# A change to a kernel

A Trainium2 kernel in Tile. Each change is traced through the code before it is run; then its result is given, and at the end why.

## The inputs

From the reference program:

~~~python
D_MODEL = 1024
BATCH = 1
SEQ = 512
DEPTH = 2
CTX_LEN = 256
GRID_W = 64
FOURIER_WIDTH = D_MODEL // 4
N_FOURIER_HEADS = 4
FOURIER_HEAD_DIM = FOURIER_WIDTH // N_FOURIER_HEADS
V_HEAD_DIM = 64
QK_NOPE_DIM = 64
QK_ROPE_DIM = 32
QK_HEAD_DIM = QK_NOPE_DIM + QK_ROPE_DIM
N_MLA_HEADS = (D_MODEL - FOURIER_WIDTH) // V_HEAD_DIM
MLA_WIDTH = N_MLA_HEADS * V_HEAD_DIM
Q_LORA_RANK = 384
KV_LORA_RANK = 128
MIX_WIDTH = FOURIER_WIDTH + MLA_WIDTH
IN_PROJ_WIDTH = FOURIER_WIDTH + Q_LORA_RANK + KV_LORA_RANK + QK_ROPE_DIM
D_FF = 2816
CONV_WIDTH = 3
ROPE_THETA = 10000.0
NORM_EPS = 1e-6
Q_BLOCK = 128
SOFTMAX_SCALE = QK_HEAD_DIM ** -0.5
N_MOD = 6
kernel_name = "hybrid_fourier_mla_convffn_dit"
_drawn_inputs = setup_inputs
def setup_inputs(seed: int = 0) -> dict:
    key = jax.random.key(seed)
    ks = jax.random.split(key, 24)
    f32 = jnp.float32
    def nrm(k, shape, scale):
        return jax.random.normal(k, shape, f32) * scale
    def gain(k, shape):
        return 1.0 + 0.02 * jax.random.normal(k, shape, f32)
    L, D = DEPTH, D_MODEL
    return {
        "x": jax.random.normal(ks[0], (BATCH, SEQ, D), f32),
        "c": jax.random.normal(ks[1], (BATCH, D), f32),
        "ctx": jax.random.normal(ks[2], (BATCH, CTX_LEN, D), f32),
        "c_ctx": jax.random.normal(ks[3], (D,), f32),
        "w_ada": nrm(ks[4], (L, D, N_MOD * D), 0.5 * D ** -0.5),
        "b_ada": nrm(ks[5], (L, N_MOD * D), 0.02),
        "g_mix": gain(ks[6], (L, D)),
        "w_in": nrm(ks[7], (L, D, IN_PROJ_WIDTH), D ** -0.5),
        "w_fourier": nrm(ks[8], (L, FOURIER_WIDTH, FOURIER_WIDTH), FOURIER_WIDTH ** -0.5),
        "b_fourier": nrm(ks[9], (L, FOURIER_WIDTH), 0.02),
        "g_q_a": gain(ks[10], (L, Q_LORA_RANK)),
        "w_q_b": nrm(ks[11], (L, Q_LORA_RANK, N_MLA_HEADS * QK_HEAD_DIM), Q_LORA_RANK ** -0.5),
        "g_kv_a": gain(ks[12], (L, KV_LORA_RANK)),
        "w_kv_b": nrm(ks[13], (L, KV_LORA_RANK, N_MLA_HEADS * (QK_NOPE_DIM + V_HEAD_DIM)), KV_LORA_RANK ** -0.5),
        "w_out": nrm(ks[14], (L, MIX_WIDTH, D), MIX_WIDTH ** -0.5),
        "g_ffn": gain(ks[15], (L, D)),
        "w_up": nrm(ks[16], (L, D, 2 * D_FF), D ** -0.5),
        "w_dw": nrm(ks[17], (L, CONV_WIDTH, 2 * D_FF), CONV_WIDTH ** -0.5),
        "b_dw": nrm(ks[18], (L, 2 * D_FF), 0.02),
        "w_down": nrm(ks[19], (L, D_FF, D), D_FF ** -0.5),
        "g_final": gain(ks[20], (D,)),
    }
def setup_inputs(seed=0):
    import zlib
    import numpy as np
    out = dict(_drawn_inputs(seed))
    spreads = {}
    factors = {'ctx': 4.223,
     'g_mix': 8.0,
     'b_fourier': 8.0,
     'g_q_a': 8.0,
     'g_kv_a': 8.0,
     'g_ffn': 6.201,
     'b_dw': 6.966,
     'g_final': 2.95}
    for name, (base, spread) in spreads.items():
        noise = np.random.default_rng([zlib.crc32(name.encode()), seed]).standard_normal(out[name].shape)
        drawn = base * np.exp(spread * noise) if base else spread * noise
        out[name] = __import__('jax').numpy.asarray(drawn.astype(out[name].dtype))
    for name, factor in factors.items():
        out[name] = (out[name] * factor).astype(out[name].dtype)
    return out
~~~

## The kernel

This version passes the check below. Parts that the changes do not touch are left out, as marked.

~~~python
from contextlib import ExitStack
import numpy as np
import concourse.bass as bass
from concourse import mybir
from concourse.masks import make_identity
F32 = mybir.dt.float32
F32R = mybir.dt.float32r
AF = mybir.ActivationFunctionType
ALU = mybir.AluOpType
AX = mybir.AxisListType
DRAM = bass.MemoryType.DRAM
PSUM = bass.MemoryType.PSUM
P = 128
D = 1024
KD = D // P
NL, NC, NT = 512, 256, 768
DEPTH = 2
GRID_W = 64
FW = 256
HD = 64
ROPE = 32
QK = 96
NH = 12
NPAIR = NH // 2
QR = 384
D_FF = 2816
NFF = D_FF // P
EPS = 1e-6
SM_SCALE = float(QK ** -0.5)
THETA = 10000.0
LAT = (0, NL)
CTX = (NL, NT)
FULL = (0, NT)
V_BADA, V_GMIX, V_GFFN, V_GQ, V_GKV, V_BF = 0, 48, 56, 64, 67, 68
NVEC = 70
V_DW, V_BDW, NDW = 0, 132, 176
NF = 258
NFC = 130
def f(ap):
    return ap.bitcast(F32)
def bc(ap, n):
    return ap.unsqueeze(len(ap.shape)).to_broadcast(list(ap.shape) + [n])
class Emit:
    def __init__(self, ctx, tc, A):
        self.tc, self.nc, self.A = tc, tc.nc, A
        nc = self.nc
        e = ctx.enter_context
        self.cp = e(tc.tile_pool(name="cp", bufs=1))
        self.sb = e(tc.tile_pool(name="sb", bufs=1))
        self.ps = e(tc.tile_pool(name="ps", bufs=1, space=PSUM))
        self.dr = e(tc.tile_pool(name="dr", bufs=1, space=DRAM))
        self.uid = 0
    NB = 2
    def nm(self, s):
        self.uid += 1
        return f"{s}_{self.uid}"
    SLOTS = {"H": 16, "x": 8, "q": 8, "k": 8, "v": 6, "p": 9, "qs": 2, "wr": 3, "wh": 4, "wl": 4}
    def t(self, tag, dt=F32, shape=None):
        return self.sb.tile(shape or [P, NT], dt, name=self.nm(tag), tag=tag, bufs=self.SLOTS[tag])
    def big(self):
        return self.ps.tile([P, 1024], F32, name=self.nm("big"), tag="big", bufs=2)
    def sm(self):
        return self.ps.tile([P, 512], F32, name=self.nm("sm"), tag="sm", bufs=4)
    def weight(self, src, nk, m=P, heng="act", leng="dve", tags=("wh", "wl")):
        nc = self.nc
        raw = self.t("wr", F32, [P, nk, m])
        nc.sync.dma_start(out=raw, in_=src)
        step = max(1, 512 // m)
        parts = []
        for i, k0 in enumerate(range(0, nk, step)):
            k1 = min(nk, k0 + step)
            wh = self.t(tags[0], F32R, [P, k1 - k0, m])
            wl = self.t(tags[1], F32R, [P, k1 - k0, m])
            pick = lambda e: e if isinstance(e, str) else e[i % len(e)]
            self.split(wh, wl, raw[:, k0:k1, :], pick(heng), pick(leng))
            parts.append((wh, wl))
        return [(parts[k // step][0][:, k % step, :], parts[k // step][1][:, k % step, :]) for k in range(nk)]
    def split(self, h, l, x, heng="act", leng="dve"):
        nc = self.nc
        if heng == "act":
            nc.scalar.copy(out=h, in_=x)
        elif heng == "dve":
            nc.vector.tensor_copy(out=h, in_=x)
        else:
            nc.gpsimd.tensor_scalar(out=h, in0=x, scalar1=1.0, scalar2=1.0, op0=ALU.mult, op1=ALU.mult)
        eng = nc.vector if leng == "dve" else nc.gpsimd
        eng.tensor_tensor(out=l, in0=x, in1=f(h), op=ALU.subtract)
    def mm3(self, out, w, x, start, stop):
        mm = self.nc.tensor.matmul
        (wh, wl), (xh, xl) = w, x
        mm(out, wh, xh, start=start, stop=False)
        mm(out, wh, xl, start=False, stop=False)
        mm(out, wl, xh, start=False, stop=stop)
    def consts(self):
        nc, A = self.nc, self.A
        cp = self.cp
        self.cc = cp.tile([P, KD, 2], F32, name="cc")
        nc.sync.dma_start(out=self.cc, in_=A["c2"])
        self.sc = cp.tile([P, KD, 32], F32, name="sc")
        nc.vector.memset(self.sc, 0.0)
        nc.scalar.activation(out=self.sc[:, :, 0:2], in_=self.cc, func=AF.Silu)
        self.vec = []
        self.mod = []
        self.A1 = []
        self.A2 = []
        self.gq = []
        for l in range(DEPTH):
            self.vec.append(cp.tile([P, NVEC], F32, name=f"vec{l}"))
            self.mod.append(cp.tile([P, 48, 2], F32, name=f"mod{l}"))
            self.A1.append(cp.tile([P, KD, 2], F32, name=f"a1_{l}"))
            self.A2.append(cp.tile([P, KD, 2], F32, name=f"a2_{l}"))
            self.gq.append(cp.tile([P, 3], F32, name=f"gq{l}"))
        nc.sync.dma_start(out=self.vec[0], in_=A["vec"][0])
        self.ident = cp.tile([P, P], F32, name="ident")
        make_identity(nc, self.ident)
        self.ones = cp.tile([P, P], F32, name="ones")
        nc.vector.memset(self.ones, 1.0)
    def late_consts(self):
        nc, A, cp = self.nc, self.A, self.cp
        self.rope = cp.tile([P, 2, NL], F32, name="rope")
        self.tc.keep_in_program_order(nc.sync.dma_start(out=self.rope, in_=A["rope"]))
        nc.sync.dma_start(out=self.vec[1], in_=A["vec"][1])
        self.gfin = cp.tile([P, KD], F32, name="gfin")
        nc.sync.dma_start(out=self.gfin, in_=A["g_final"])
        for l in range(DEPTH):
            nc.vector.tensor_scalar(out=self.gq[l], in0=self.vec[l][:, V_GQ:V_GQ + 3], scalar1=SM_SCALE, scalar2=None, op0=ALU.mult)
    def ada(self, l, ch, tags):
        nc = self.nc
        ws = []
        for k in range(KD):
            w = self.t(tags[k % (len(tags) - 1)], F32, [P, 512])
            nc.sync.dma_start(out=w, in_=self.A["w_ada"][l, ch, k])
            ws.append(w)
        def run():
            acc = self.sm()
            for k in range(KD):
                g = k % 4
                nc.tensor.matmul(acc[32 * g:32 * g + 32, :], self.sc[:, k, :], ws[k], start=k < 4, stop=k >= 4)
            r = self.t(tags[-1], F32, [P, 512])
            nc.scalar.copy(out=r, in_=acc)
            return lambda: fin(r)
        def fin(r):
            tp = self.sm()
            for q in range(4):
                nc.tensor.transpose(out=tp[:, q * P:(q + 1) * P], in_=r[:, q * P:(q + 1) * P], identity=self.ident)
            c0 = 4 * ch
            m = self.mod[l][:, c0:c0 + 4, :]
            view = tp.rearrange("p (q j s) -> p q s j", q=4, j=4)[:, :, 0:2, :]
            nc.vector.tensor_reduce(out=m, in_=view, axis=AX.X, op=ALU.add)
# ... lines 150 to 154 left out
            else:
                return
            nc.vector.scalar_tensor_tensor(out=a[:, o:o + w, :], in0=m[:, :w, :], scalar=1.0, in1=bc(self.vec[l][:, v + o:v + o + w], 2), op0=ALU.add, op1=ALU.mult)
        return run
    def ada_rows(self):
        nc, A = self.nc, self.A
        cut = NT
        tiles = [(0, c) for c in range(40, 48)] + [(1, c) for c in range(48)]
        groups = [tiles[i:i + 3] for i in range(0, len(tiles), 3)]
        hold = {}
        def start():
            c0, c1, rest = (self.t("p") for _ in range(3))
            for s, c in enumerate((c0, c1)):
                nc.sync.dma_start(out=c, in_=A["c_row"][s:s + 1, :cut].to_broadcast([P, cut]))
                nc.sync.dma_start(out=rest[:, 256 * s:256 * s + 256], in_=A["c_row"][s:s + 1, cut:].to_broadcast([P, D - cut]))
            for c in (c0, c1, rest[:, :512]):
                nc.scalar.activation(out=c[:, :], in_=c[:, :], func=AF.Silu)
            hold["c"] = [(c0, rest[:, 0:256]), (c1, rest[:, 256:512])]
        def load(gi):
            n = len(groups[gi])
            ws = [self.t("p") for _ in range(n)]
            tail = self.t("p", F32, [P, 3, D - cut])
            nc.sync.dma_start(out=tail[:, :n, :], in_=A["w_ada_t"][gi, :, :n, cut:])
            for j in range(n):
                nc.sync.dma_start(out=ws[j], in_=A["w_ada_t"][gi, :, j, :cut])
            hold["w"] = [(ws[j], tail[:, j, :]) for j in range(n)]
        def dots(gi):
            n = len(groups[gi])
            part = self.sb.tile([P, 2, 3, 2], F32, name=self.nm("part"), tag="part", bufs=2)
            ws = hold.pop("w")
            junk = self.t("p")
            for j in range(n):
                l, c = groups[gi][j]
                for s in range(1 if l == 1 and c >= 16 else 2):
                    for q in range(2):
                        w = ws[j][q]
                        dot = nc.vector.scalar_tensor_tensor(out=junk[:, :w.shape[-1]], in0=w, scalar=1.0, in1=hold["c"][s][q], op0=ALU.mult, op1=ALU.mult, accum_out=part[:, q, j, s:s + 1])
                        self.tc.keep_in_program_order(dot)
            i = 0
            while i < n:
                l, c = groups[gi][i]
                both = not (l == 1 and c >= 16)
                m = len([g for g in groups[gi][i:] if g[0] == l and (not (l == 1 and g[1] >= 16)) == both])
                e = 2 if both else 1
                mod = self.mod[l][:, c:c + m, :e]
                nc.vector.tensor_tensor(out=mod, in0=part[:, 0, i:i + m, :e], in1=part[:, 1, i:i + m, :e], op=ALU.add)
                nc.vector.tensor_tensor(out=mod, in0=mod, in1=bc(self.vec[l][:, V_BADA + c:V_BADA + c + m], e), op=ALU.add)
                i += m
        def job(i):
            if i == 0:
                start()
            if i > 0:
                dots(i - 1)
            if i < len(groups):
                load(i)
            else:
                for a, c, v, e in ((self.A1[1], 8, V_GMIX, 2), (self.A2[1], 32, V_GFFN, 1)):
                    nc.vector.scalar_tensor_tensor(out=a[:, :, :e], in0=self.mod[1][:, c:c + KD, :e], scalar=1.0, in1=bc(self.vec[1][:, v:v + KD], e), op0=ALU.add, op1=ALU.mult)
        return [lambda i=i: job(i) for i in range(len(groups) + 1)]
    def stat_begin(self, cnt):
        return {"acc": None, "n": 0, "cnt": cnt}
    def sq_add(self, st, xk):
        nc = self.nc
# ... lines 218 to 223 left out
            nc.vector.scalar_tensor_tensor(out=sq, in0=st["acc"], scalar=eps, in1=sq, op0=ALU.add, op1=ALU.add)
            st["acc"] = sq
        else:
            nc.vector.tensor_tensor(out=st["acc"], in0=st["acc"], in1=sq, op=ALU.add)
        st["n"] += 1
    def stat_end(self, st):
        nc = self.nc
        acc, cnt = st["acc"], st["cnt"]
        n = acc.shape[-1]
        if st["n"] == 1:
            nc.vector.tensor_scalar(out=acc, in0=acc, scalar1=EPS * cnt / P, scalar2=None, op0=ALU.add)
        s = self.sm()[:, :n]
        nc.tensor.matmul(s, self.ones, acc, start=True, stop=True)
        y = self.t("p")[:, :n]
        u = self.t("p")[:, :n]
        nc.scalar.activation(out=y, in_=s, func=AF.Ln, scale=1.0 / cnt)
        nc.scalar.activation(out=y, in_=y, func=AF.Exp, scale=-0.5)
        nc.scalar.activation(out=u, in_=y, func=AF.Square)
        nc.vector.scalar_tensor_tensor(out=u, in0=s, scalar=-0.5 / cnt, in1=u, op0=ALU.mult, op1=ALU.mult)
        nc.vector.scalar_tensor_tensor(out=y, in0=u, scalar=1.5, in1=y, op0=ALU.add, op1=ALU.mult)
        return y
    def norm_apply(self, x, rstd, seg, a, b, s, H, keep=False):
        nc = self.nc
        lo, hi = seg
        n = hi - lo
        for k in range(KD):
            v = self.t("qs")[:, :n]
            nc.vector.scalar_tensor_tensor(out=v, in0=x[k][:, lo:hi], scalar=a[:, k, s:s + 1], in1=rstd, op0=ALU.mult, op1=ALU.mult)
            h, l = H[k]
            nc.scalar.activation(out=h[:, lo:hi], in_=v, func=AF.Identity, bias=b[:, k, s:s + 1])
            nc.vector.scalar_tensor_tensor(out=l[:, lo:hi], in0=v, scalar=b[:, k, s:s + 1], in1=f(h)[:, lo:hi], op0=ALU.add, op1=ALU.subtract)
            if keep:
                nc.gpsimd.tensor_scalar(out=x[k][:, lo:hi], in0=v, scalar1=1.0, scalar2=b[:, k, s:s + 1], op0=ALU.mult, op1=ALU.add)
    def affine(self, x, k0, k1, s, seg, H):
        nc = self.nc
        lo, hi = seg
        for k in range(k0, k1):
            h, l = H[k]
            c = 4 * (k // 2) + 2 + k % 2
            a, b = self.A1[0][:, k, s:s + 1], self.mod[0][:, c, s:s + 1]
            xk = x[k][:, lo:hi]
            nc.scalar.activation(out=h[:, lo:hi], in_=xk, func=AF.Identity, scale=a, bias=b)
            eng = nc.vector if k % 2 == 0 else nc.gpsimd
            eng.tensor_scalar(out=xk, in0=xk, scalar1=a, scalar2=b, op0=ALU.mult, op1=ALU.add)
            nc.vector.tensor_tensor(out=l[:, lo:hi], in0=xk, in1=f(h)[:, lo:hi], op=ALU.subtract)
    def norm_x(self, x, seg):
        lo, hi = seg
        st = self.stat_begin(D)
        for k in range(KD):
            self.sq_add(st, x[k][:, lo:hi])
        return self.stat_end(st)
    def hl(self, tag):
        return self.t(tag, F32R), self.t(tag, F32R)
    def xs(self, p, lo, hi):
        return p[0][:, lo:hi], p[1][:, lo:hi]
    def group(self, names, l):
        accs = {}
        for n in names:
            segs = [LAT] if l == 1 and n[0] in "qf" else [LAT, CTX]
            if n not in ("q1", "f0") or len(names) == 2:
                b = self.big()
                accs[n] = [(b[:, lo:hi], lo, hi) for lo, hi in segs], [(b[:, :segs[-1][1]], 0, segs[-1][1])]
            else:
                pc = [(self.sm()[:, :hi - lo], lo, hi) for lo, hi in segs]
                accs[n] = pc, pc
        return accs
    def feed(self, accs, ws, H, ks, segs=(LAT, CTX)):
        for k in ks:
            for n in accs:
                for acc, lo, hi in accs[n][0]:
                    if (lo, hi) in segs:
                        self.mm3(acc, ws[n][k], self.xs(H[k], lo, hi), k == 0, k == KD - 1)
# ... lines 296 to 345 left out
        for lo, hi in segs:
# ... lines 347 to 356 left out
    def rot(self, raw):
        nc = self.nc
        sh = self.t("p")
        nc.vector.stream_shuffle(out=sh[:, :NL], in_=raw[:, :NL], mask=[(i + 16) % 32 for i in range(32)])
        nc.vector.tensor_tensor(out=sh[:, :NL], in0=sh[:, :NL], in1=self.rope[:, 1, :], op=ALU.mult)
        nc.gpsimd.tensor_tensor(out=raw[:, :NL], in0=raw[:, :NL], in1=self.rope[:, 0, :], op=ALU.mult)
        nc.vector.tensor_tensor(out=raw[:, :NL], in0=raw[:, :NL], in1=sh[:, :NL], op=ALU.add)
    def dft_c(self):
        raw, h, l = self.t("qs", F32, [P, 256]), self.t("v", F32R, [P, 256]), self.t("v", F32R, [P, 256])
        self.nc.sync.dma_start(out=raw, in_=self.A["dft_c"])
        self.split(h, l, raw)
        return h, l
    def dft_tabs(self, s, th, tl):
        src = self.A["dft_x"] if s else self.A["dft_l"]
        n, half = src.shape[0], src.shape[-1]
        tabs = []
        for i in range(n):
            raw = self.t("qs", F32, [P, 2, half])
            self.nc.sync.dma_start(out=raw, in_=src[i])
            h, l = self.t(th, F32R, [P, 2, half]), self.t(tl, F32R, [P, 2, half])
            self.split(h, l, raw)
            tabs.append((h, l))
        return tabs
    def fourier(self, l, o, segs, mix):
# ... lines 381 to 384 left out
        for lo, hi in segs:
# ... lines 386 to 389 left out
            AB = []
# ... lines 391 to 423 left out
    def attention(self, l, o, segs, mix, fillers):
# ... lines 425 to 427 left out
        K = {}
# ... lines 429 to 434 left out
        Q = {}
        def fresh(c):
            K[c], Q[c] = self.hl("k"), self.hl("q")
            r = slice(64, 128) if c % 2 == 0 else slice(0, 64)
            for dst, src in zip(K[c], krs):
                nc.gpsimd.tensor_scalar(out=dst[r, :], in0=f(src)[r, :], scalar1=1.0, scalar2=1.0, op0=ALU.mult, op1=ALU.mult)
            if c:
                r = slice(rope_at[c] ^ 32, (rope_at[c] ^ 32) + 32)
                o = rope_at[c]
                zero = self.ident[r, o:o + 32].unsqueeze(1).to_broadcast([32, nq // 32, 32])
                for dst in Q[c]:
                    nc.gpsimd.tensor_scalar(out=dst[r, :nq].rearrange("p (a b) -> p a b", b=32), in0=zero, scalar1=1.0, scalar2=1.0, op0=ALU.mult, op1=ALU.mult)
        def heads(w, xin, dst, cuts):
            for lo, hi in cuts:
                acc = self.sm()[:, :hi - lo]
                for k in range(len(xin)):
                    self.mm3(acc, w[k], self.xs(xin[k], lo, hi), k == 0, k == len(xin) - 1)
                for j in range(2):
                    h, lw = dst[j]
                    r = slice(64 * j, 64 * j + 64)
                    nc.scalar.copy(out=h[r, lo:hi], in_=acc[r])
                    nc.vector.tensor_tensor(out=lw[r, lo:hi], in0=acc[r], in1=f(h)[r, lo:hi], op=ALU.subtract)
# ... lines 457 to 476 left out
        def scores(p, qt):
            q0 = qt * P
            Pn = []
            k0, nk = (0, NT) if q0 < NL else (NL, NC)
            for j in range(2):
                c = 2 * (p % 2) + j
                r = rows[c]
                (kh, kl), (qh, ql) = K[c], Q[c]
                if nk == NT:
                    b = self.big()
                    ranges = ((0, 512), (512, 768))
                else:
                    b = self.sm()
                    ranges = ((0, 256),)
                for lo, hi in ranges:
                    self.mm3(b[:, lo:hi], (qh[r, q0:q0 + P], ql[r, q0:q0 + P]), (kh[r, k0 + lo:k0 + hi], kl[r, k0 + lo:k0 + hi]), True, True)
                st = self.sb.tile([P, 4], F32, name=self.nm("st"), tag="st", bufs=6)
                nc.vector.tensor_reduce(out=st[:, 0:1], in_=b[:, :nk], axis=AX.X, op=ALU.max, negate=True)
                e = self.t("p")
                nc.scalar.activation(out=e[:, :nk], in_=b[:, :nk], func=AF.Exp, bias=st[:, 0:1], accum_out=st[:, 1:2])
                nc.vector.reciprocal(out=st[:, 2:3], in_=st[:, 1:2])
                nc.gpsimd.tensor_scalar(out=e[:, :nk], in0=e[:, :nk], scalar1=st[:, 2:3], scalar2=1.0, op0=ALU.mult, op1=ALU.mult)
                Pn.append(e)
            return p, qt, Pn, k0 // P, nk // P
        PT = {}
        def av(u):
# ... lines 503 to 507 left out
            for j in range(2):
                for g, i0 in enumerate(range(0, nt, 3)):
                    n = min(nt, i0 + 3) - i0
                    tp = self.sm()[:, :n * P].rearrange("p (i q) -> p i q", q=P)
                    for i in range(n):
                        nc.tensor.transpose(out=tp[:, i, :], in_=Pn[j][:, (i0 + i) * P:(i0 + i + 1) * P], identity=self.ident)
                    eng = nc.scalar.copy if g == 0 else nc.vector.tensor_copy
                    eng(out=PT[j][g][:, :n, c:c + P], in_=tp)
            if c == 0:
                return
            acc = self.sm()[:, :2 * P]
            for i in range(nt):
                for j in range(2):
                    hd = (2 * p + j) * HD
                    nc.tensor.matmul(acc[64 * j:64 * j + 64], V[t0 + i][:, hd:hd + HD], PT[j][i // 3][:, i % 3, :], start=i == 0, stop=i == nt - 1)
            h, lw = mix[2 + p]
            q = slice((qt - 1) * P, (qt + 1) * P)
            nc.scalar.copy(out=h[:, q], in_=acc)
            nc.vector.tensor_tensor(out=lw[:, q], in0=acc, in1=f(h)[:, q], op=ALU.subtract)
        project(0)
        ahead = [scores(0, qt) for qt in range(1)]
        self.fourier(l, o, segs, mix)
        wv = [self.weight(A["w_v"][l, i], 1, 384)[0] for i in range(2)]
        V = []
        for tt in range(NT // P):
            v = self.t("v")
            for i in range(2):
                acc = self.sm()[:, :384]
                self.mm3(acc, self.xs(ckv, tt * P, tt * P + P), wv[i], True, True)
                (nc.scalar.copy if i == 0 else nc.vector.tensor_copy)(out=v[:, i * 384:i * 384 + 384], in_=acc)
            V.append(v)
        pend = []
        nqt = nq // P
        for p in range(NPAIR):
            mix[2 + p] = self.hl("H")
            for qt in range(nqt):
                u = ahead.pop(0) if ahead else scores(p, qt)
                if qt == 1 and p + 1 < NPAIR:
                    project(p + 1)
                if len(pend) >= 2:
                    av(pend.pop(0))
                pend.append(u)
                if fillers:
                    fillers.pop(0)()
        while pend:
            av(pend.pop(0))
    def load_x(self, segs, srcs):
        x = [self.t("x") for _ in range(KD)]
        for k in range(KD):
            for (lo, hi), src in zip(segs, srcs):
                self.nc.sync.dma_start(out=x[k][:, lo:hi], in_=src[:, k, :])
        return x
    def ln_exp(self):
        self.tc.keep_in_program_order(self.nc.scalar.preload_act_table_set("natural_log_exp_and_others"))
    def strm(self, lo):
        return 0 if lo < NL else 1
    def project_x(self, load, nk, src, gate, x, segs, done, tick=lambda m: None, stagger=False):
        nc = self.nc
        st = [self.stat_begin(D) for _ in segs] if done else None
        nb = self.NB
        order = [(m, (0, 1)) for m in range(nb)]
        order += [(m, (0,)) for m in range(nb, 8)] + [(m, (1,)) for m in range(7, nb - 1, -1)]
        if not done:
            order = [(m, tuple(range(len(segs)))) for m in range(KD)]
        ws = {}
        late = []
        def flush():
            while late:
                s, xm = late.pop(0)
                self.sq_add(st[s], xm)
                if st[s]["n"] == KD:
                    done(s, self.stat_end(st[s]))
        if stagger:
            order = order[2:]
            accs = {}
            for m in range(2):
                ws[m] = load(m, ("wh", "wl"))
                for s, (lo, hi) in enumerate(segs):
                    acc = accs[m, s] = self.sm()[:, :hi - lo]
                    for k in range(nk - 1):
                        self.mm3(acc, ws[m][k], self.xs(src(k), lo, hi), k == 0, False)
            for m in range(2):
                for s, (lo, hi) in enumerate(segs):
                    self.mm3(accs[m, s], ws[m][nk - 1], self.xs(src(nk - 1), lo, hi), False, True)
                    xm = x[m][:, lo:hi]
                    c = self.strm(lo)
                    nc.vector.scalar_tensor_tensor(out=xm, in0=accs[m, s], scalar=gate[:, m, c:c + 1], in1=xm, op0=ALU.mult, op1=ALU.add)
                tick(m)
        for m, ss in order:
            if m not in ws:
                ws = {**{a: b for a, b in ws.items() if a == m - 1}, m: load(m, ("v", "v") if done and m < 6 and ss == (1,) and m % 2 else ("wh", "wl"))}
            wide = self.big() if m == 0 and done else None
            for s in ss:
                lo, hi = segs[s]
                acc = wide[:, lo:hi] if wide is not None else self.sm()[:, :hi - lo]
                for k in range(nk):
                    self.mm3(acc, ws[m][k], self.xs(src(k), lo, hi), k == 0, k == nk - 1)
                xm = x[m][:, lo:hi]
                c = self.strm(lo)
                nc.vector.scalar_tensor_tensor(out=xm, in0=acc, scalar=gate[:, m, c:c + 1], in1=xm, op0=ALU.mult, op1=ALU.add)
                if done:
                    flush()
                    late.append((s, xm))
            tick(m)
        flush()
    def w_out(self, l, mix, x, segs, done):
        load = lambda m, tags: self.weight(self.A["w_out"][l, m], KD, leng=("dve", "pool"), tags=tags)
        self.project_x(load, KD, lambda k: mix[k], self.mod[l][:, 16:24, :], x, segs, done)
    def pre_up(self, l):
        return {i: [self.weight(self.A["w_up"][l, i, gv], KD, heng="pool", leng="pool", tags=("q", "k")) for gv in range(2)] for i in range(1 if l == 0 else 2)}
    def ffn_first(self, l, x, H, fillers, pre, done, xs_dr):
        nc, A = self.nc, self.A
        vec = self.sb.tile([P, NDW], F32, name=self.nm("dw"), tag="dw", bufs=1)
        nc.sync.dma_start(out=vec, in_=A["dw"][l])
        gt = self.mod[l][:, 40:48, :]
        segs = (LAT, CTX)
        HF = NT // 2
        G, dram = {}, {}
        resident = range(16, NFF)
        def dw(gv, i, t):
            ft = gv * NFF + i
            return vec[:, V_DW + t * 44 + ft:V_DW + t * 44 + ft + 1]
        def bdw(gv, i):
            ft = gv * NFF + i
            return vec[:, V_BDW + ft:V_BDW + ft + 1]
        def gated(i, ys):
            nc.vector.tensor_tensor(out=ys[1], in0=ys[0], in1=ys[1], op=ALU.mult)
            if i in resident:
                G[i] = (self.t("q", F32R), self.t("k", F32R))
                self.split(*G[i], ys[1])
            else:
                dram[i] = self.dr.tile([P, NT], F32, name=self.nm("g"))
                nc.sync.dma_start(out=dram[i], in_=ys[1])
        def up(i):
            ws = pre.get(i) or [self.weight(A["w_up"][l, i, gv], KD) for gv in range(2)]
            bs = []
            for gv in range(2):
                if i % 2 == 0:
                    b = self.big()
                    bs.append([b[:, lo:hi] for lo, hi in segs])
                else:
                    bs.append([self.sm()[:, :hi - lo] for lo, hi in segs])
            for s, sg in enumerate(segs):
                for k in range(KD):
                    for gv in range(2):
                        self.mm3(bs[gv][s], ws[gv][k], self.xs(H[k], *sg), k == 0, k == KD - 1)
            ys = []
            for gv in range(2):
# ... lines 656 to 665 left out
        H = [H[k] for k in range(KD)]
        half = lambda t, c: [(h[:, c * HF:c * HF + HF], lw[:, c * HF:c * HF + HF]) for h, lw in t]
        B = {"11": half(H[:4], 0), "21": half(H[4:], 0), "22": half(H[4:], 1), "T1": half(H[:4], 1), "T2": [], "T3": [], "T4": []}
        first = []
        def combos():
            for j in range(4):
# ... lines 672 to 678 left out
                nc.vector.tensor_tensor(out=t4, in0=t2, in1=b21, op=ALU.add)
                first.append(t1)
                for n, src, tag, leng in (("T2", t2, "x", "dve"), ("T3", t3, "x", "pool"), ("T4", t4, "qk"[j % 2], "dve")):
                    o = self.t(tag, F32R, [P, 2, HF])
                    self.split(o[:, 0, :], o[:, 1, :], src, leng=leng)
                    B[n].append((o[:, 0, :], o[:, 1, :]))
        def combos_last():
            for (h, lw), src in zip(B["T1"], first):
                self.split(h, lw, src)
        def sums(i):
            gate, val = (self.t("wr", F32, [P, 2, 4 * P]) for _ in range(2))
            for gv, raw in enumerate((gate, val)):
                nc.sync.dma_start(out=raw, in_=A["w_up"][l, i, gv].rearrange("p (a k) m -> p a (k m)", a=2))
            a11, a12, a21, a22 = gate[:, 0, :], gate[:, 1, :], val[:, 0, :], val[:, 1, :]
            add = lambda o, a, b: nc.gpsimd.tensor_tensor(out=o, in0=a, in1=b, op=ALU.add)
            s1, s2 = (self.t("qs", F32, [P, 4 * P]) for _ in range(2))
            W = {}
            def sp(n, src, leng):
                wh, wl = self.t("wh", F32R, [P, 4 * P]), self.t("wl", F32R, [P, 4 * P])
                self.split(wh, wl, src, leng=leng)
                W[n] = [(wh[:, j * P:j * P + P], wl[:, j * P:j * P + P]) for j in range(4)]
            add(s1, a21, a22)
            sp("11", a11, "dve")
            add(s2, s1, a11)
            sp("s2", s2, "pool")
            sp("12", a12, "dve")
            add(a21, a21, a11)
            sp("s3", a21, "pool")
            add(a12, a12, s2)
            sp("s1", s1, "pool")
            sp("22", a22, "pool")
            sp("s4", a12, "pool")
            return W
        def up7(i):
            W = sums(i)
            us = [self.t("v") for _ in range(2)]
            u11, u12, u21, u22 = (us[g][:, c * HF:c * HF + HF] for g in range(2) for c in range(2))
            v, wide = nc.vector, []
            def prod(a, b):
                if a in ("s1", "22"):
                    if not wide:
                        t = self.big()
                        wide.extend((t[:, 512:512 + HF], t[:, :HF]))
                    acc = wide.pop()
                else:
                    acc = self.sm()[:, :HF]
                for j in range(4):
                    self.mm3(acc, W[a][j], B[b][j], j == 0, j == 3)
                return acc
            nc.scalar.copy(out=u11, in_=prod("11", "11"))
            v.tensor_tensor(out=u12, in0=prod("s2", "T2"), in1=u11, op=ALU.add)
            v.tensor_tensor(out=u11, in0=prod("12", "21"), in1=u11, op=ALU.add)
            v.tensor_tensor(out=u21, in0=prod("s3", "T3"), in1=u12, op=ALU.add)
            p5 = prod("s1", "T1")
            v.scalar_tensor_tensor(out=u22, in0=p5, scalar=-1.0, in1=u21, op0=ALU.mult, op1=ALU.subtract)
            v.tensor_tensor(out=u12, in0=p5, in1=u12, op=ALU.add)
            v.tensor_tensor(out=u21, in0=prod("22", "T4"), in1=u21, op=ALU.subtract)
            v.tensor_tensor(out=u12, in0=prod("s4", "22"), in1=u12, op=ALU.add)
            ys = []
            for gv in range(2):
                u, y = us[gv], self.t("v")
                nc.scalar.activation(out=y[:, 1:NT], in_=u[:, 0:NT - 1], func=AF.Identity, bias=bdw(gv, i), scale=dw(gv, i, 0))
                nc.scalar.copy(out=y[:, 0:NL + 1:NL], in_=bdw(gv, i).to_broadcast([P, 2]))
                v.scalar_tensor_tensor(out=y, in0=u, scalar=dw(gv, i, 1), in1=y, op0=ALU.mult, op1=ALU.add)
                v.memset(u[:, NL:NL + 1], 0.0)
                v.scalar_tensor_tensor(out=y[:, 0:NT - 1], in0=u[:, 1:NT], scalar=dw(gv, i, 2), in1=y[:, 0:NT - 1], op0=ALU.mult, op1=ALU.add)
                if gv == 0:
                    nc.scalar.activation(out=y, in_=y, func=AF.Silu)
                ys.append(y)
            gated(i, ys)
        def down(g0, g1, last, stagger=False):
            load = lambda m, tags: self.weight(A["w_down"][l, m, :, g0:g1, :], g1 - g0, leng=("dve", "pool") if last else "pool", tags=tags)
            self.project_x(load, g1 - g0, lambda k: G[g0 + k], gt, x, segs, done if last else None, lambda m: tick(m % 8 < 7 and not last), stagger)
        def tick(due):
            if due and fillers:
                fillers.pop(0)()
        up(0)
        combos()
        up(1)
        combos_last()
        for i in range(2, NFF):
            up7(i)
            tick(i in (4, 6, 8, 10, 12, 14, 16, 18, 20))
        x[:] = [self.t("x") for _ in range(KD)]
        for k in range(KD):
            nc.sync.dma_start(out=x[k], in_=xs_dr[:, k, :])
        def fetch(ids, th, tl):
            for i in ids:
                raw = self.t("v")
                nc.sync.dma_start(out=raw, in_=dram[i])
                G[i] = (self.t(th, F32R), self.t(tl, F32R))
                self.split(*G[i], raw, leng="pool")
        fetch(range(0, 8), "H", "H")
        down(16, NFF, False, True)
        fetch(range(8, 16), "q", "k")
        down(0, 8, False)
        while fillers:
            fillers.pop(0)()
        self.ln_exp()
        down(8, 16, True)
    def ffn(self, l, x, H, segs, fillers, pre, done):
        nc = self.nc
        vec = self.sb.tile([P, NDW], F32, name=self.nm("dw"), tag="dw", bufs=1)
        nc.sync.dma_start(out=vec, in_=self.A["dw"][l])
        gt = self.mod[l][:, 40:48, :]
        streams = [LAT, CTX] if segs[-1][1] == NT else [LAT]
        nt = segs[-1][1]
        G = {}
        groups = [(0, 7), (7, 14), (14, 22)]
        def up(i, pre):
            ys, bs = [], []
            ws = pre or [self.weight(self.A["w_up"][l, i, gv], KD) for gv in range(2)]
            for gv in range(2):
                if i % 2 == 0:
                    b = self.big()
                    bs.append({s: b[:, s[0]:s[1]] for s in streams})
                else:
                    bs.append({s: self.sm()[:, :s[1] - s[0]] for s in streams})
            loops = [(gv, k) for k in range(KD) for gv in range(2)] if i == 0 else [(gv, k) for gv in range(2) for k in range(KD)]
            def mms(gv, k, sg):
                s = streams[self.strm(sg[0])]
                self.mm3(bs[gv][s][:, sg[0] - s[0]:sg[1] - s[0]], ws[gv][k], self.xs(H[k], *sg), k == 0, k == KD - 1)
            if pre:
                for sg in segs:
# ... lines 803 to 809 left out
            for gv in range(2):
                ft = gv * NFF + i
                y = self.t("v")
                dw = lambda t: vec[:, V_DW + t * 44 + ft:V_DW + t * 44 + ft + 1]
                for s in streams:
                    s0, s1 = s
# ... lines 816 to 828 left out
        def down(g0, g1, last):
            load = lambda m, tags: self.weight(self.A["w_down"][l, m, :, g0:g1, :], g1 - g0, leng=("dve", "pool") if last else "dve", tags=tags)
            self.project_x(load, g1 - g0, lambda k: G[g0 + k], gt, x, segs if last or len(streams) == 2 else [LAT], done if last else None, lambda m: tick(m in (2, 5)))
        def tick(due):
            if due and fillers:
                fillers.pop(0)()
        nxt = 0
        for gi, (g0, g1) in enumerate(groups):
            lastg = gi == len(groups) - 1
            while nxt < min(NFF, g1 + (0 if lastg else 1)):
                up(nxt, pre.get(nxt))
                nxt += 1
                tick(nxt % 4)
            if lastg:
                while fillers:
                    fillers.pop(0)()
                self.ln_exp()
                down(g0, g1, True)
                return
            down(g0, g1, False)
    def program(self):
        nc, A = self.nc, self.A
        self.consts()
        x = [self.t("x") for _ in range(KD)]
        idx = {"kv": 0, "q0": 1, "q1": 2, "q2": 3}
        def begin(s, seg, src):
            lo, hi = seg
            for k in range(KD):
                nc.sync.dma_start(out=x[k][:, lo:hi], in_=src[:, k, :])
            rstd = self.norm_x(x, seg)
            for k in range(KD):
                eng = nc.gpsimd if k % 4 == 3 else nc.vector
                eng.tensor_tensor(out=x[k][:, lo:hi], in0=x[k][:, lo:hi], in1=rstd, op=ALU.mult)
        self.ln_exp()
        begin(0, LAT, A["xT"])
        H = [self.hl("H") for _ in range(KD)]
        first = ("kv", "q0")
        runs = [self.ada(0, 0, "qkv")]
        pre = {n: self.weight(A["w_in"][0, idx[n]], KD, leng="pool") for n in first}
        runs.append(self.ada(0, 1, "qkv"))
        begun = self.group(first, 0)
        for i in range(2):
            ks = range(2 * i, 2 * i + 2)
# ... lines 872 to 888 left out
        self.late_consts()
        spill = None
        for l in range(DEPTH):
            first = l == 0
            segs = [LAT, CTX] if first else [LAT]
            fl = self.ada_jobs(0, range(4, 8), "qkq") if first else []
            o = self.w_in(l, H, pre, fl, begun if first else {})
            while fl:
                fl.pop(0)()
            mix = {m: self.hl("H") for m in range(2)}
            fl = self.ada_jobs(0, range(8, 10), "HH") if first else []
            self.attention(l, o, segs, mix, fl)
            x = self.load_x(segs, [A["xT"], A["ctxT"]] if first else [spill])
            fsegs = segs if first else [(0, 256), (256, 512)]
            pre = self.pre_up(l)
            xs_dr = self.dr.tile([P, KD, NT], F32, name="xs_dr") if first else None
            def normed(s, rstd):
                if first:
                    lo, hi = fsegs[s]
                    for k in range(KD):
                        nc.sync.dma_start(out=xs_dr[:, k, lo:hi], in_=x[k][:, lo:hi])
                self.norm_apply(x, rstd, fsegs[s], self.A2[l], self.mod[l][:, 24:32, :], s if first else 0, mix, first)
            self.w_out(l, mix, x, fsegs, normed)
            nxt = {}
            def next_layer(s, rstd):
                if s == 0:
                    nxt["H"] = [self.hl("H") for _ in range(KD)]
                self.norm_apply(x, rstd, fsegs[s], self.A1[1], self.mod[1][:, 0:8, :], s, nxt["H"])
                if s == 0:
                    nxt["spill"] = self.dr.tile([P, KD, NL], F32, name="spill")
                    for k in range(KD):
                        nc.sync.dma_start(out=nxt["spill"][:, k, :], in_=x[k][:, :NL])
            def final(s, rstd):
                lo, hi = fsegs[s]
                for k in range(0, KD, 2):
                    y = self.t("p")[:, :2 * (hi - lo)].rearrange("p (j n) -> p j n", j=2)
                    for j in range(2):
                        nc.vector.scalar_tensor_tensor(out=y[:, j, :], in0=x[k + j][:, lo:hi], scalar=self.gfin[:, k + j:k + j + 1], in1=rstd, op0=ALU.mult, op1=ALU.mult)
                    nc.sync.dma_start(out=A["out"][:, k:k + 2, lo:hi], in_=y)
            fl = self.ada_rows() if first else []
            if first:
                self.ffn_first(l, x, mix, fl, pre, next_layer, xs_dr)
            else:
                self.ffn(l, x, mix, fsegs, fl, pre, final)
            if first:
                H, pre, spill = nxt["H"], {}, nxt["spill"]
    def ada_jobs(self, l, chunks, tags):
        hold = {}
        def job(c):
            fin = hold.pop("fin", None)
            if fin:
                fin()
            run = hold.pop("run", None)
            if run:
                hold["fin"] = run()
            if c is not None:
                hold["run"] = self.ada(l, c, tags)
        return [lambda c=c: job(c) for c in list(chunks) + [None, None]]
def dft_tables(n):
    half = n // 2 + 2
    i = np.arange(n)[:, None] * np.arange(half)[None, :]
    ang = 2.0 * np.pi * (i % n) / n
    sc = 1.0 / np.sqrt(n)
    t = np.stack([np.cos(ang) * sc, np.sin(ang) * sc], axis=1)
    t[:, :, n // 2 + 1:] = 0.0
    return t.astype(np.float32).reshape(n // P, P, 2, half)
def shape_constants():
    k = np.arange(HD)
    ang = 2.0 * np.pi * ((k[:, None] * k[None, :]) % HD) / HD
    c = np.zeros((P, 256), np.float64)
    for g in range(2):
# ... lines 960 to 966 left out
    q = np.tile(np.arange(GRID_W, dtype=np.float32), rows)
    a = np.concatenate([r[:, None] * inv, q[:, None] * inv], axis=-1).astype(np.float32)
    cos, sin = np.cos(a.astype(np.float64)).T, np.sin(a.astype(np.float64)).T
    rope = np.stack([np.concatenate([cos, cos]), np.concatenate([-sin, sin])], axis=1)
    rope = np.tile(rope, (4, 1, 1)).astype(np.float32)
# ... lines 972 to 977 left out
def mtiles(w, k):
    n = w.shape[-1] // P
    return w.reshape(DEPTH, k, P, n, P).transpose(0, 3, 2, 1, 4)
def feat(v):
    return v.reshape(-1, P).T
def layout(i):
# ... lines 984 to 993 left out
    a["w_ada_t"] = cols.reshape(D, -1, 3, P).transpose(1, 3, 2, 0)
    a["c_row"] = np.concatenate([i["c"], i["c_ctx"][None]], axis=0)
    order = [perm + list(range(2 * KD, 48)), list(range(48))]
    a["vec"] = np.stack([np.concatenate([
        feat(i["b_ada"][l])[:, order[l]], feat(i["g_mix"][l]), feat(i["g_ffn"][l]), feat(i["g_q_a"][l]),
        feat(i["g_kv_a"][l]), feat(i["b_fourier"][l])], axis=1) for l in range(DEPTH)])
    a["dw"] = np.stack([np.concatenate([feat(i["w_dw"][l]), feat(i["b_dw"][l])], axis=1) for l in range(DEPTH)])
# ... lines 1001 to 1003 left out
    q = i["w_q_b"].reshape(DEPTH, QR, NH, QK)
    order = [4 * g + h for g in range(NH // 4) for h in (3, 1, 0, 2)]
    q = np.concatenate([q[..., :64].reshape(DEPTH, QR, 768), q[:, :, order, 64:].reshape(DEPTH, QR, 384)], axis=-1)
    a["w_q"] = mtiles(q, 3)
    kv = i["w_kv_b"].reshape(DEPTH, P, NH, 128)
    a["w_k"] = kv[..., :64].reshape(DEPTH, P, NPAIR, P).transpose(0, 2, 1, 3)
    a["w_v"] = kv[..., 64:].reshape(DEPTH, P, 2, 384).transpose(0, 2, 1, 3)
    a["w_four"] = mtiles(i["w_fourier"], 2)
    a["w_out"] = mtiles(i["w_out"], KD)
    a["w_up"] = mtiles(i["w_up"], KD).reshape(DEPTH, 2, NFF, P, KD, P).transpose(0, 2, 1, 3, 4, 5)
    a["w_down"] = mtiles(i["w_down"], NFF)
    a["g_final"] = feat(i["g_final"])
    return {k: np.ascontiguousarray(v) for k, v in a.items()}
def kernel(**inputs):
# ... lines 1018 to 1020 left out
    arrays = layout(inputs)
    nc = bacc.Bacc("TRN2", target_bir_lowering=False, num_devices=1)
    A = {}
    for name, v in arrays.items():
        A[name] = nc.dram_tensor(f"in_{name}", v.shape, mybir.dt.from_np(v.dtype), kind="ExternalInput").ap()
    A["out"] = nc.dram_tensor("out_0", (P, KD, NL), F32, kind="ExternalOutput").ap()
    with tile.TileContext(nc, schedule_with_timeline_sim=True) as tc, ExitStack() as ctx:
        Emit(ctx, tc, A).program()
    r = run_bass_kernel_spmd(nc, [{f"in_{k}": v for k, v in arrays.items()}], core_ids=[0])
# ... lines 1030 to 1032 left out
~~~

## The check

Each version is built for the chip and then run in the instruction-level simulator with its race detector on. The run must end, and the outputs must be finite and agree with the reference within bounds. A version can fail by a data race, a semaphore race, a deadlock, NaN or inf, wrong values, a read of memory that it has not written, or a refusal by the build. The simulator fills memory that was never written with NaN and refuses most reads of bytes that still belong to an earlier tile. Tile gives a tile its slot at its first write; tiles of one tag take their slots in the order in which the code first writes them, while other ready work may be reordered; a deadlock over slots is found when the kernel is built. The race detector takes semaphore waits and drains, with what follows from them, as order. Queue order serves between TensorE's matmuls and transposes, except in the row-tile case below; on another engine it does not order a compute instruction's write after an earlier compute instruction's read, whatever the distance. It also counts as data races, when nothing orders them, two engines on one PSUM bank and 32-partition quadrant, reads included; two matmuls from different row tiles of one tiling mode into one bank and quadrant; and two Pool instructions in which different Q7 cores both read or both write the same 16 partitions, the cores being counted from each operand's start partition. A wait on an engine's compute instruction covers its earlier compute instructions. Most reads of SBUF or PSUM bytes last written under another tensor's name are refused, padding included.

## Change 1, to the kernel above

~~~diff
--- before.py
+++ after.py
@@ -170,10 +170,12 @@
             for c in (c0, c1, rest[:, :512]):
                 nc.scalar.activation(out=c[:, :], in_=c[:, :], func=AF.Silu)
             hold["c"] = [(c0, rest[:, 0:256]), (c1, rest[:, 256:512])]
+        early = 5
         def load(gi):
             n = len(groups[gi])
-            ws = [self.t("p") for _ in range(n)]
-            tail = self.t("p", F32, [P, 3, D - cut])
+            tags = "kqkq" if gi < early else "pppp"
+            ws = [self.t(tags[j]) for j in range(n)]
+            tail = self.t(tags[3], F32, [P, 3, D - cut])
             nc.sync.dma_start(out=tail[:, :n, :], in_=A["w_ada_t"][gi, :, :n, cut:])
             for j in range(n):
                 nc.sync.dma_start(out=ws[j], in_=A["w_ada_t"][gi, :, j, :cut])
@@ -182,7 +184,7 @@
             n = len(groups[gi])
             part = self.sb.tile([P, 2, 3, 2], F32, name=self.nm("part"), tag="part", bufs=2)
             ws = hold.pop("w")
-            junk = self.t("p")
+            junk = self.t("q" if gi < early else "p")
             for j in range(n):
                 l, c = groups[gi][j]
                 for s in range(1 if l == 1 and c >= 16 else 2):
@@ -578,17 +580,19 @@
                 if st[s]["n"] == KD:
                     done(s, self.stat_end(st[s]))
         if stagger:
-            order = order[2:]
+            order = order[3:]
             accs = {}
-            for m in range(2):
+            for m in range(3):
                 ws[m] = load(m, ("wh", "wl"))
+                wide = self.big() if m == 0 else None
                 for s, (lo, hi) in enumerate(segs):
-                    acc = accs[m, s] = self.sm()[:, :hi - lo]
-                    for k in range(nk - 1):
+                    acc = accs[m, s] = self.sm()[:, :hi - lo] if m else wide[:, lo:hi]
+                    for k in range(4):
                         self.mm3(acc, ws[m][k], self.xs(src(k), lo, hi), k == 0, False)
-            for m in range(2):
+            for m in range(3):
                 for s, (lo, hi) in enumerate(segs):
-                    self.mm3(accs[m, s], ws[m][nk - 1], self.xs(src(nk - 1), lo, hi), False, True)
+                    for k in range(4, nk):
+                        self.mm3(accs[m, s], ws[m][k], self.xs(src(k), lo, hi), False, k == nk - 1)
                     xm = x[m][:, lo:hi]
                     c = self.strm(lo)
                     nc.vector.scalar_tensor_tensor(out=xm, in0=accs[m, s], scalar=gate[:, m, c:c + 1], in1=xm, op0=ALU.mult, op1=ALU.add)
@@ -610,9 +614,9 @@
                     late.append((s, xm))
             tick(m)
         flush()
-    def w_out(self, l, mix, x, segs, done):
+    def w_out(self, l, mix, x, segs, done, tick):
         load = lambda m, tags: self.weight(self.A["w_out"][l, m], KD, leng=("dve", "pool"), tags=tags)
-        self.project_x(load, KD, lambda k: mix[k], self.mod[l][:, 16:24, :], x, segs, done)
+        self.project_x(load, KD, lambda k: mix[k], self.mod[l][:, 16:24, :], x, segs, done, tick)
     def pre_up(self, l):
         return {i: [self.weight(self.A["w_up"][l, i, gv], KD, heng="pool", leng="pool", tags=("q", "k")) for gv in range(2)] for i in range(1 if l == 0 else 2)}
     def ffn_first(self, l, x, H, fillers, pre, done, xs_dr):
@@ -700,8 +704,8 @@
             add(s1, a21, a22)
             sp("11", a11, "dve")
             add(s2, s1, a11)
+            sp("12", a12, "dve")
             sp("s2", s2, "pool")
-            sp("12", a12, "dve")
             add(a21, a21, a11)
             sp("s3", a21, "pool")
             add(a12, a12, s2)
@@ -726,8 +730,9 @@
                     self.mm3(acc, W[a][j], B[b][j], j == 0, j == 3)
                 return acc
             nc.scalar.copy(out=u11, in_=prod("11", "11"))
+            p2 = prod("12", "21")
             v.tensor_tensor(out=u12, in0=prod("s2", "T2"), in1=u11, op=ALU.add)
-            v.tensor_tensor(out=u11, in0=prod("12", "21"), in1=u11, op=ALU.add)
+            v.tensor_tensor(out=u11, in0=p2, in1=u11, op=ALU.add)
             v.tensor_tensor(out=u21, in0=prod("s3", "T3"), in1=u12, op=ALU.add)
             p5 = prod("s1", "T1")
             v.scalar_tensor_tensor(out=u22, in0=p5, scalar=-1.0, in1=u21, op0=ALU.mult, op1=ALU.subtract)
@@ -758,7 +763,7 @@
         combos_last()
         for i in range(2, NFF):
             up7(i)
-            tick(i in (4, 6, 8, 10, 12, 14, 16, 18, 20))
+            tick(i in (5, 8, 11, 14, 17, 20))
         x[:] = [self.t("x") for _ in range(KD)]
         for k in range(KD):
             nc.sync.dma_start(out=x[k], in_=xs_dr[:, k, :])
@@ -908,7 +913,9 @@
                     for k in range(KD):
                         nc.sync.dma_start(out=xs_dr[:, k, lo:hi], in_=x[k][:, lo:hi])
                 self.norm_apply(x, rstd, fsegs[s], self.A2[l], self.mod[l][:, 24:32, :], s if first else 0, mix, first)
-            self.w_out(l, mix, x, fsegs, normed)
+            fl = self.ada_rows() if first else []
+            ticks = iter(range(99))
+            self.w_out(l, mix, x, fsegs, normed, lambda m: fl.pop(0)() if first and next(ticks) < 5 else None)
             nxt = {}
             def next_layer(s, rstd):
                 if s == 0:
@@ -925,7 +932,6 @@
                     for j in range(2):
                         nc.vector.scalar_tensor_tensor(out=y[:, j, :], in0=x[k + j][:, lo:hi], scalar=self.gfin[:, k + j:k + j + 1], in1=rstd, op0=ALU.mult, op1=ALU.mult)
                     nc.sync.dma_start(out=A["out"][:, k:k + 2, lo:hi], in_=y)
-            fl = self.ada_rows() if first else []
             if first:
                 self.ffn_first(l, x, mix, fl, pre, next_layer, xs_dr)
             else:
~~~

### Trace

1. Hunks in order.
- a. `load`: groups 0 to 4 take `ws` from tags k, q, k and `tail` from q instead of p.
- b. `dots`: `junk` from q for groups 0 to 4.
- c. `project_x` stagger: three m instead of two, a `big` tile for m=0, k split into 0..3 and 4..nk-1. Touches wh, wl, wr, sm, big.
- d. `w_out` gains `tick`.
- e. `sums`: `sp("12")` moves before `sp("s2")`.
- f. `up7`: `prod("12","21")` is issued before `prod("s2","T2")` and read later.
- g. Filler ticks in the `up7` loop drop from nine to six.
- h. `ada_rows()` is created before `w_out`; five jobs run inside it.
- i. The old creation is removed.

2. Hunk c, accumulation. Only `down(16, NFF, False, True)` staggers: nk=6, done=None, order is m=0..7 with both segments, and `order[3:]` leaves m=3..7. `start` is at k=0, `stop` at k=5. `wide[:, 0:512]` is bank 0 and `wide[:, 512:768]` bank 1, so each open group has its own bank. m=1,2 take four sm tiles, equal to `bufs=4`. Could a fifth sm be wanted before a release? `tick` runs only `ada_rows` jobs, which use no PSUM, and m=3 comes after the gate reads. The PSUM count fits exactly.

3. Hunk c, weight slots. `SLOTS` gives `"wh": 4, "wl": 4`. In `weight`, `step = max(1, 512 // m)` = 4, and `range(0, 6, 4)` = 0, 4, so each load makes two wh tiles: part a (k 0..3) and part b (k 4,5). Write order within wh:
- 1: m0a, 2: m0b, 3: m1a, 4: m1b, 5: m2a, 6: m2b.

Old code held two m, four tiles. TensorE program order is now:
- P0: m0 k0..3 (reads m0a), P1: m1 k0..3 (m1a), P2: m2 k0..3 (m2a)
- P3: m0 k4,5 (m0b), P4: m1 k4,5 (m1b), P5: m2 k4,5 (m2b).

Does tile 5 or 6 wait on a release that waits on itself? Tile 5 needs one free slot: m0a is released after P0, which needs only tiles already placed. P2 then runs. Tile 6 needs a second slot: m1a is released after P1. It is read only in P5. Live at worst: m0b, m1b, m2a, m2b, which is four. The splits of tiles 5 and 6 wait on P0 and P1, whose inputs are earlier splits and the `G[16..19]` tiles. wl follows the same sequence. The three raws fill `"wr": 3`. The cut `range(4)` matches the part boundary, so no cycle forms.

4. Job count. `tiles` has 8+48 = 56 entries, 19 groups, 20 jobs (0..19). Ticks: five in `w_out` (jobs 0..4); six in `up7` (jobs 5..10 at i=5..20); `down(16,22)` ticks m=0..6, seven (jobs 11..17); `down(0,8)` runs 18, 19. The old count put nine before `down(16,22)`, the new eleven. The gate `mod[0][:, 40:48]` comes from groups 0..2, dotted in jobs 1..3, before any `down`. `A1[1]` is written in job 19, before `down(8,16,True)`. For l=1 `first and` short-circuits on the empty list.

5. Who writes what the early jobs read? `vec[0]` is loaded in `consts`, `vec[1]` in `late_consts`. Group 2 is (0,46), (0,47), (1,0), so job 3 reads `vec[1]`, loaded before the layer loop. `part` is fully written for e=2 in these groups. `w_out` reads `mod[0][:, 16:24]`, columns the row jobs do not write. No read precedes its write.

6. Tags q and k during `w_out` (8 slots each). `pre_up(0)` precedes: one i, two gv, nk=8, two parts each: four q and four k tiles, live until `up(0)`, after `w_out`. Four of each remain, provided attention's Q and K are done (attention is partly left out). `w_out` order has 2+6+6 = 14 entries, so ticks 0..4 come after m=0,1,2,3,4.
- Job 0: `start` takes three p; load(0) takes k, q, k, q. q: 4+2 = 6; k: 6.
- Job 1: junk makes q 7; dots(0) releases group 0; load(1) takes two q, two k.
- Job 4: dots(3), load(4). Afterwards q holds 4+2, k 4+2.

Each load's slots are free or freed by the preceding dots, which wait on nothing later. `tail` is 3×256 = 768 fp32, the tag's existing size.

7. Group 4 stays live until job 5 at `up7(5)`. Does `combos` overflow? After `up(0)` the four pre tiles of each tag are released. `combos` allots T4 with `"qk"[j % 2]`: two q, two k, live to `up7(21)`. Until job 5: q = 2 (group 4) + 2 (T4) = 4, plus junk for gi=4 = 5; k = 4. Job 5 loads group 5 into p. From i=16, `gated` adds six q and six k: 2+6 = 8, with group 4 gone since i=5. `early = 5` ends the q/k use in time. Lines left out of `up` and `combos` may allot further tiles and are not guessed at.

8. Tag p (9 slots). Three tiles from `start` are now live from the first tick of `w_out`. `sq_add` is partly left out, so its tag is unseen; `stat_end` takes y and u from p. If the two statistics hold one accumulator and one transient each in p: 3 + 2 + 1 + 2 = 8, within 9. In the FFN: 3 + 4 (load) + 1 (junk) = 8, plus printed `up7` use of none, since it takes v, qs, wr. In `down(8,16,True)` all jobs are finished and p is free.

9. Hunk e. wh write order: 11, 12, s2, s3, s1, 22, s4. TensorE order after hunk f: 11, 12, s2, s3, s1, 22, s4. They agree, so each fifth tile waits on an earlier product. `add(a12, a12, s2)` on Pool overwrites a12 after its split read it, in code order as before; Tile tracks that write-after-read. s2 is written before `sp("s2")`. Values are unchanged.

10. Hunk f. `p2` is an sm tile holding a12·b21. `u12 = prod(s2,T2) + u11` still reads u11 before `u11 = p2 + u11` overwrites it. sm order: 11, 12, s2, s3, then s4 as fifth, which takes the slot freed by the copy of 11. `p2` is released by its VectorE read, needing only s2's product. One PSUM input per VectorE instruction remains.

11. ScalarE neighbours. The Silu of `start` now falls inside `w_out`, before the Ln and Exp of `stat_end`. The Trainium skill, ScalarE: Activation LUTs, states that a function missing from the active set gives wrong results without a fault, and that a back-end pass places a load before each activation needing one. Attention's Exp, earlier Silu and `ln_exp` preloads already mix sets; the switch here adds loads rather than changing values. This stays a small risk.

12. Weighing. No certain fault was found. The riskiest new access is the six wh/wl tiles over four slots in the stagger; `for k in range(4)` closes it by releasing m0a and m1a before m2a and m2b are needed. Next is q/k pressure, closed by `early = 5`. A slot deadlock through unseen allocations is the remaining possibility. The version is expected to pass.

Verdict before the run: it passes the check (chance of passing: 80 in 100).

### Result

The version passed the check.

## Why change 1 passed

A near version deadlocked:

~~~text
DeadlockException: Deadlock detected!
Tile dw_2723_13070 (needed by I-13071, InstDMACopy from kernel.py::787) is waiting for a slot of tag 'dw' of pool 'sb' (bufs=1); all of that tag's slots are held by dw_1027_4608.
Tile p_964_4235 (needed by I-4236, InstActivation from kernel.py::221) is waiting for a slot of tag 'p' of pool 'sb' (bufs=9); all of that tag's slots are held by p_884_3836, p_885_3837, p_886_3838, p_899_3918, p_912_3981, p_954_4191, p_955_4192, p_956_4193, p_957_4194.
[cut]
~~~

From that version to this one:

~~~diff
--- before.py
+++ after.py
@@ -916,5 +916,5 @@
             fl = self.ada_rows() if first else []
             ticks = iter(range(99))
-            self.w_out(l, mix, x, fsegs, normed, lambda m: fl.pop(0)() if first and next(ticks) < 6 else None)
+            self.w_out(l, mix, x, fsegs, normed, lambda m: fl.pop(0)() if first and next(ticks) < 5 else None)
             nxt = {}
             def next_layer(s, rstd):
~~~

The place that breaks in the near version is tag p (nine slots) while the `ada_rows` jobs run inside `w_out`. Two lines together keep it right: `early = 5` sends groups 0 to 4 to k and q, and `next(ticks) < 5` runs only jobs 0 to 4 there. Since `job(i)` calls `load(i)`, no group loaded in `w_out` takes p; only the three tiles of `start` are added.

With `< 6`, job 5 runs after m=5 and loads group 5 with `"pppp"`: four tiles, released only by the dots of job 6, at `up7(5)`. That holds seven, and the message puts the `sq_add` activation's tile in p. It lists nine holders as runs of three (p_884 to p_886), two singles (p_899, p_912) and four (p_954 to p_957): `start`, the two statistic accumulators and group 5. The numbers that `nm` gives agree: counting on from p_884, with one tile per `sq_add`, the second `sq_add` of each statistic falls on 899 and 912, `load(5)` on 954 to 957, and the `sq_add` flushed at m=6 on 964. p_964 needs a tenth slot. The accumulators are released only when `stat_end` runs, which needs the waiting `sq_add`; group 5 waits on the FFN behind it. The `dw` line is a downstream wait.

The rule comes from the code and the message: tiles live across a region, together with the transients that the region needs beside them, must not exceed `bufs`, and the holders of all of a tag's slots must not be released only by work behind the waiter. The build finds this, so no program results. The simulator pass settles nothing about the chip.

The trace in hindsight. The forecast was right, but step 12 ranked wh/wl and q/k first and omitted p, where the near version broke. Step 8 held the deciding count, 3 + 2 + 1 + 2 = 8 of 9, resting on a guess at the left-out `sq_add` tag; the message confirms p. It never named `next(ticks) < 5` against `early = 5` as what keeps four more tiles out. Step 6's tick positions and counts stand. Steps 6 and 7 rested on left-out attention, `up` and `combos` lines; the pass settles that those add no slot deadlock, and that step 11's table switch leaves values within bounds in the simulator. Step 8's sum does not match its words: one accumulator and one transient each give 3 + 2 + 2 + 2 = 9, not 8, which still fits nine slots.

To carry over. When filler jobs are moved into an earlier phase, list the tiles each job leaves live until the next job runs, add them per tag to that phase's own long-lived tiles and the transients it needs beside them, and compare with `bufs`. Check that the tick limit and the cut-off that selects the tag agree.
